# A change to a kernel

A Trainium2 kernel in raw Bass. Each change is traced through the code before it is run; then its result is given, and at the end why.

## The inputs

From the reference program:

~~~python
D_MODEL = 1024
BATCH = 1
SEQ = 256
DEPTH = 1
MEM_LEN = 256
HEAD_DIM = 64
N_HEADS = D_MODEL // HEAD_DIM
N_KV_GROUPS = 4
HEADS_PER_GROUP = N_HEADS // N_KV_GROUPS
CMP_BLOCK = 32
CMP_STRIDE = 16
SEL_BLOCK = 64
SEL_TOP_N = 16
WINDOW = 512
Q_BLOCK = 128
SEL_Q_CHUNK = 16
CONV_CH = D_MODEL
CONV_WIDTH = 31
X_HEADS = 4
X_HEAD_DIM = D_MODEL // X_HEADS
D_FF = int(math.ceil(8 * D_MODEL / 3 / 256)) * 256
REL_BUCKETS = 32
REL_MAX_DIST = 128
EPS = 1e-6
SPLIT_SIZES = (
    2 * CONV_CH,
    N_HEADS * HEAD_DIM,
    N_KV_GROUPS * HEAD_DIM,
    N_KV_GROUPS * HEAD_DIM,
    N_KV_GROUPS * HEAD_DIM,
    N_KV_GROUPS * HEAD_DIM,
    N_KV_GROUPS * HEAD_DIM,
    N_KV_GROUPS * HEAD_DIM,
    3 * N_HEADS,
    D_MODEL,
    D_MODEL,
)
N_IN = sum(SPLIT_SIZES)
SPLIT_POINTS = tuple(int(v) for v in np.cumsum(SPLIT_SIZES)[:-1])
D_MIX = D_MODEL
D_A = D_MIX // 2
D_B = D_MIX - D_A
A_GROUPS = 8
A_GROUP_DIM = D_A // A_GROUPS
CHUNK = 128
B_HEADS = 8
N_KEYS = 128
def setup_inputs(seed=0):
    out = dict(first_inputs(seed))
    for name, value in second_inputs(seed + 1).items():
        if name != "x":
            out[name + "_2"] = value
    return out
def setup_inputs(seed=0):
    import zlib
    import numpy as np
    out = dict(_drawn_inputs(seed))
    spreads = {}
    factors = {'norm_mix_g': 3.104,
     'conv_ln_g': 2.726,
     'norm_x_g': 6.649,
     'ln_v_g_2': 10.55,
     'ln_v_b_2': 9.861,
     'b_spatial_2': 10.412,
     'out_norm_a_g_2': 10.774,
     'out_norm_b_g_2': 10.305,
     'norm2_g_2': 9.936,
     'final_norm_g_2': 8.178,
     'conv_dw_b': 3.234,
     'conv_ln_b': 4.726,
     'norm_ffn_g': 4.305}
    for name, (base, spread) in spreads.items():
        noise = np.random.default_rng([zlib.crc32(name.encode()), seed]).standard_normal(out[name].shape)
        drawn = base * np.exp(spread * noise) if base else spread * noise
        out[name] = __import__('jax').numpy.asarray(drawn.astype(out[name].dtype))
    for name, factor in factors.items():
        out[name] = (out[name] * factor).astype(out[name].dtype)
    return out
~~~

## The kernel

This version passes the check below. Parts that the changes do not touch are left out, as marked.

~~~python
from contextlib import ExitStack
import math
import numpy as np
import concourse.bass as bass
from concourse import mybir
F32 = mybir.dt.float32
F32R = mybir.dt.float32r
U32 = mybir.dt.uint32
ALU = mybir.AluOpType
ACT = mybir.ActivationFunctionType
AX = mybir.AxisListType.X
P = 128
S = 256
TT = S // P
D = 1024
KC = D // P
RING = 4
# ... lines 18 to 20 left out
G, R, HD = 4, 4, 64
NH = G * R
# ... lines 23 to 26 left out
FC = 22
H2, HD2 = 8, 64
PH, TOPK, NK = 8, 16, 128
NEXP = 128
# ... lines 31 to 38 stand in the diff
HEADS_ALONE = (5, 10, 15)
GATE_UNITS = 16 - len(HEADS_ALONE)
PWOUT = [(0, 0), (0, 1), (0, 2), (1, 0), (0, 3), (1, 1), (0, 4), (1, 2), (0, 5), (1, 3), (0, 6), (1, 4), (0, 7), (1, 5), (1, 6), (1, 7)]
for _name, _n in STAGES:
# ... lines 43 to 45 left out
def build(nc, stream, xT_d, memT_d, cols_d, dw_d, onehot_d, relb_d, pos_d, w1_d, w2_d, ident_d, iota_d,
          lnv_d, rope_d, wsT_d, bs_d, lc_d, skT_d, fg_d, out_d):
    ctx = ExitStack()
    with ctx:
        def sb(name, shape, dt=F32):
            return ctx.enter_context(nc.sbuf_tensor(name, shape, dt))
        def sem(name):
            return ctx.enter_context(nc.semaphore(name))
        raw = sb("ring_raw", [P, RING, D])
        w_hi = sb("ring_hi", [P, RING, D], F32R)
        w_lo = sb("ring_lo", [P, RING, D], F32R)
# ... lines 57 to 62 left out
        ones = sb("ones_mean", [P, P])
# ... lines 64 to 71 left out
        def at(offset, *dims):
            n = int(np.prod(dims))
            v = arena[:, offset:offset + n]
            if len(dims) == 2:
                v = v.rearrange("p (a b) -> p a b", a=dims[0])
            elif len(dims) == 3:
                v = v.rearrange("p (a b c) -> p a b c", a=dims[0], b=dims[1])
            elif len(dims) == 4:
                v = v.rearrange("p (a b c d) -> p a b c d", a=dims[0], b=dims[1], c=dims[2])
            return v
        xT = at(0, KC, S)
        hf = at(2048, KC, S)
        sq = at(4096, KC, S)
        cacc = at(6144, KC, S)
        qT = at(8192, KC, S)
        kcT, vcT, ksT, kwT = (at(10240 + 512 * n, 2, S) for n in range(4))
        vrows = at(12288, TT, 512)
# ... lines 89 to 94 stand in the diff
        vx = at(25600, TT, D)
        vconv = at(27648, KC, CONV_W - 1 + S)
        prob = at(29936, 2, 800)
        dw = at(31536, KC, CONV_W)
# ... lines 99 to 102 left out
        gates = at(32194, 3, NH, TT)
# ... lines 104 to 106 left out
        gate = at(6144, 2, S)
        csum = at(2048, S)
        onehot = at(6144, 512)
        relb = at(6656, NH)
        brow = at(6688, 512)
# ... lines 112 to 114 left out
        ua, va = at(6144, TT, 512), at(7168, TT, 512)
# ... lines 116 to 150 left out
        row_hot = [[act_hot[:, j, :] for j in range(TB)], [std_hot[:, 0, :], std_hot[:, 1, :], ident[:], ones[:]]]
        fin = at(0, TT, D)
        fsq = at(2048, TT, D)
        fg = hot[:].rearrange("p q t i -> p (q t i)")
        bank = [ctx.enter_context(nc.psum_tensor(f"bank{b}", [P, 512], F32)) for b in range(8)]
        bias_d = nc.dram_tensor("bias_rows", [NH, 512], F32, kind="Internal")
        landed = [sem(f"unit_landed{s}") for s in range(RING)]
        hi_ready = sem("hi_ready")
        lo_ready = sem("lo_ready")
        unit_done = sem("unit_done")
# ... lines 161 to 167 stand in the diff
        norm_sq = sem("norm_sq")
        col_sum = sem("col_sum")
        col_std = sem("col_std")
        silu_done = sem("silu_done")
# ... lines 172 to 176 left out
        brow_done = sem("brow_done")
# ... lines 178 to 186 left out
        biased = sem("biased")
# ... lines 188 to 192 left out
        conv_sum = sem("conv_sum")
        conv_cent = sem("conv_cent")
        conv_sq = sem("conv_sq")
        csum_done = sem("csum_done")
# ... lines 197 to 201 left out
        conv_act = sem("conv_act")
# ... lines 203 to 238 left out
        ehid_hi = sem("ehid_hi")
        ehid_ready = sem("ehid_ready")
        fin_bank, fin_sq = sem("fin_bank"), sem("fin_sq")
        fin_out = sem("fin_out")
# ... lines 243 to 252 stand in the diff
        def gate_unit(hh):
            return None if hh in HEADS_ALONE else hh - sum(a < hh for a in HEADS_ALONE)
        def pwout_unit(kind, n):
            return U["pwout"] + PWOUT.index((kind, n))
# ... lines 257 to 261 left out
        def _(sp):
# ... lines 263 to 267 left out
            for half in range(2):
                c = slice(half * KC // 2, (half + 1) * KC // 2)
                sp.dma_start(hf[:, c, :], memT_d[:, c, :]).then_inc(mem_in[half], 16)
# ... lines 271 to 284 left out
        def _(pe):
            def take(b, name=None):
                if uses[b]:
                    pe.wait_ge(bank_free[b], uses[b])
                uses[b] += 1
                if name is not None:
                    filled[name] = (b, uses[b])
            def drained(*banks):
                for b in banks:
                    pe.wait_ge(bank_free[b], uses[b])
            def unit(u):
                pe.wait_ge(lo_ready, u + 1)
            def three(out, wh, wl, xh, xl, start, stop, **kw):
                pe.matmul(out, wh, xh, start=start, stop=False, **kw)
                pe.matmul(out, wh, xl, start=False, stop=False, **kw)
                return pe.matmul(out, wl, xh, start=False, stop=stop, **kw)
            def chunk_ready(k, c):
                pe.wait_ge(opnd_ready, READY[k] - KC + c + 1)
            def project_cols(u, b, name=None, first=None):
                s = u % RING
                unit(u)
                take(b, name)
                for c in range(KC):
                    c0 = slice(c * P, (c + 1) * P)
                    if first is not None:
                        chunk_ready(first, c)
                    m = three(bank[b][:, 0:S], w_hi[:, s, c0], w_lo[:, s, c0], a_hi[:, c, :], a_lo[:, c, :],
                              c == 0, c == KC - 1)
                m.then_inc(unit_done, 1)
            def project_rows(u0, b, name, first=None):
                for t in range(TT):
                    take(b + t, (name, t))
                for j in range(4):
                    row_unit(u0, j, b, first)
# ... lines 319 to 333 left out
            def operand(k):
                if k in FROM_PSUM:
                    drained(4, 5, 6, 7)
                else:
                    pe.wait_ge(opnd_ready, READY[k])
            def norm(k, b=3):
                take(b, ("norm", k))
                for c in range(KC):
                    pe.wait_ge(norm_sq, SQUARED[k] + c + 1 if k else 1)
                    m = pe.matmul(bank[b][:, 0:S], ones[:], sq[:, c, :], start=c == 0, stop=c == KC - 1)
                m.then_inc(norm_sum, 1)
            def norm_cols(k, b):
                take(b, ("cols", k))
                for c in range(KC):
                    pe.wait_ge(norm_sq, SQUARED[k] + c + 1)
                    for t in range(TT):
                        m = pe.matmul(bank[b][:, 2 * t:2 * t + 2], sq[:, c, t * P:(t + 1) * P], mean2[:, c, :],
                                      start=c == 0 and t == 0, stop=c == KC - 1, skip_group_check=True)
                m.then_inc(col_sum, 1)
            cj = 0
# ... lines 354 to 366 stand in the diff
                    cj += 1
            pe.wait_ge(w1_in, 16 * 9)
            for kv in range(2):
                pe.wait_ge(z_in[kv], 64)
                take(kv)
# ... lines 372 to 378 left out
            drained(0)
            take(2, "kcmp")
            pe.matmul(bank[2][:, 0:G * NCMP], w2[0:HD, 0, :], cmid[0:HD, 0, :], start=True, stop=True).then_inc(cmp_o, 1)
            drained(1)
            take(3, "vcmp")
# ... lines 384 to 387 left out
            drained(*range(8))
# ... lines 389 to 391 left out
            def nsa_scores(pair):
                for hh in (2 * pair, 2 * pair + 1):
                    for b in range(2):
                        take(2 * (hh % 2) + b, ("s", b, hh))
# ... lines 396 to 407 left out
            def nsa_transposes(hh):
                s = hh % 2
                pe.wait_ge(scaled, hh + 1)
                for b in range(2):
                    take(4 + b, ("pT", b, hh))
# ... lines 413 to 418 left out
            def nsa_values(pair):
                take(6, ("o", pair))
# ... lines 421 to 438 left out
            u = U["gates"]
            unit(u)
            for t in range(TT):
                t0 = slice(t * P, (t + 1) * P)
                take(4 + t, ("gates", t))
                for c in range(KC):
                    n0 = slice(c * P, c * P + 3 * NH)
                    o, s = bank[4 + t][:, 0:3 * NH], u % RING
# ... lines 447 to 450 left out
            project_rows(U["v"], 6, "v")
            drained(4, 5)
            def gate_slot(n):
                if gate_unit(n) is not None:
                    project_cols(U["gattn"] + gate_unit(n), 7, ("gate", gate_unit(n)))
            for pair in range(NH // 2):
                nsa_transposes(2 * pair)
                if pair + 1 < NH // 2:
                    nsa_scores(pair + 1)
                nsa_transposes(2 * pair + 1)
# ... lines 461 to 477 stand in the diff
                    for b in range(4):
                        take(b, (name, b))
                for c in range(KC):
# ... lines 481 to 486 left out
            for kind, n in PWOUT:
                u = pwout_unit(kind, n)
                if kind == 0:
                    project_cols(u, 4 + n % 4, ("pw", n), O_CONV if n == 0 else None)
# ... lines 491 to 493 left out
            def x_query(n):
                project_cols(U["xq"] + n, (4, 5, 0, 1, 4, 5, 4, 5)[n], ("xq", n), O_X if n == 0 else None)
            def x_scores(h):
                for k in range(2):
                    emptied(pe, ("xq", 2 * h + k))
                take(6, ("xs", h))
# ... lines 500 to 504 left out
            def x_transposes(h):
                pe.wait_ge(xs_scaled, h + 1)
                take(7, ("xpt", h))
# ... lines 508 to 512 left out
            def x_values(h):
                b0 = 4 if h else 2
                emptied(pe, ("xpt", h))
                drained(b0, b0 + 1)
                if h >= 2:
                    pe.wait_ge(xo_ready, 2 * h)
                for k in range(2):
                    d0 = h * XHD + k * P
                    for kt in range(2):
                        m = pe.matmul(bank[b0 + k][:, 0:S], vx[:, kt, d0:d0 + P], xpT[:, h % 2, kt * S:(kt + 1) * S],
                                      start=kt == 0, stop=kt == 1)
                    m.then_inc(xo_done, 1)
            def x_out(n):
                pe.wait_ge(xo_ready, max(n + 1, 2))
                xh, xl = (h_hi, h_lo) if n < 2 else (a_hi, a_lo)
                rows_out(U["xo"] + n, n, xh[:, n, :], xl[:, n, :], "xo", xo_bank)
            x_query(0)
            x_query(1)
            norm(N_X)
# ... lines 532 to 626 left out
            drained(6, 7)
# ... lines 628 to 659 left out
            def mix_transposes(half):
                pe.wait_ge(mix_ready, TT * (half + 1))
                drained(6, 7)
# ... lines 663 to 736 left out
            for t in range(TT):
                pe.wait_ge(routed, t + 1)
                take(6 + t, ("route", t))
# ... lines 740 to 755 left out
            u0 = U["expert_u"] + EARLY
# ... lines 757 to 784 left out
        def _(pool):
            pool.wait_ge(mem_in[0], 16)
            pool.dma_start(xT, xT_d).then_inc(x_in, 16)
            pool.dma_start(onehot[0:32], onehot_d).then_inc(onehot_in, 16)
            pool.dma_start(relb[0:32], relb_d).then_inc(onehot_in, 16)
# ... lines 790 to 792 left out
            pool.memset(ones[:], 1.0 / D).then_inc(init, 1)
            pool.memset(eps[:], EPS).then_inc(init, 1)
            pool.memset(vconv[:, :, 0:CONV_W - 1], 0.0).then_inc(init, 1)
            for kv in range(2):
                pool.memset(z[kv][:, G, :], 0.0).then_inc(pool_seq, 1)
            emptied(pool, "brow")
            pool.wait_ge(brow_sb, 1)
            pool.dma_start(bias_d.ap(), brow[0:NH]).then_inc(brow_out, 16)
# ... lines 801 to 812 left out
            for kv, (name, src) in enumerate((("kc", kcT), ("vc", vcT))):
# ... lines 814 to 820 left out
            for kv in range(2):
                pool.wait_ge(unit_done, U["uconv"] + 14 + 3 * kv)
                pool.dma_start(w1[:, kv, :, :].rearrange("p a b -> p (a b)"), w1_d[kv]).then_inc(w1_in, 16)
            for hh in range(NH):
# ... lines 825 to 827 left out
                for b in range(3):
                    for t in range(TT):
                        n0, n1 = [(0, P), (P, 384)][t] if b < 2 else (t * NCMP, (t + 1) * NCMP)
# ... lines 831 to 836 stand in the diff
                    if hh == after_head:
                        pool.wait_ge(taps, 2 * (CONV_W - 1) * (pair + 1))
                        if pair == 0:
                            pool.tensor_tensor(csum, cacc[:, 0, :], cacc[:, 1, :], ALU.add).then_inc(csum_seq, 1)
                        else:
                            pool.wait_ge(csum_seq, 2 * pair - 1)
                            pool.tensor_tensor(csum, csum, cacc[:, 2 * pair, :], ALU.add).then_inc(csum_seq, 1)
                            pool.wait_ge(csum_seq, 2 * pair)
                            ins = pool.tensor_tensor(csum, csum, cacc[:, 2 * pair + 1, :], ALU.add)
                            ins.then_inc(csum_seq if pair < 3 else csum_done, 1)
# ... lines 847 to 869 left out
            pool.dma_start(fg, fg_d.to_broadcast([P, D])).then_inc(fg_in, 16)
        @block.scalar
        def _(act):
            rounded, seq = [0], [0]
            def hi(u, slot):
# ... lines 875 to 877 left out
                act.activation(w_hi[:, slot, :], raw[:, slot, :], ACT.Copy).then_inc(hi_ready, 1)
            def hi_to(n):
                for u in range(rounded[0], min(n, UNITS)):
                    hi(u, u % RING)
                rounded[0] = max(rounded[0], n)
# ... lines 883 to 886 left out
            def from_unit(u):
                hi_to(u + RING)
                act.wait_ge(unit_done, u + 1)
            def copy_cols(name, n, dst, scale=1.0, func=ACT.Copy):
# ... lines 891 to 893 left out
            def copy_rows(name, first, dst, scale=1.0, func=ACT.Copy):
                from_unit(first + 3)
                for t in range(TT):
                    b, _ = filled[(name, t)]
                    act.activation(dst[t], bank[b][:, :], func, scale=scale).then_inc(bank_free[b], 1)
            def norm(k, b=3):
                act.wait_ge(norm_sum, k + 1)
                act.activation(std[:], bank[b][:, 0:S], ACT.Sqrt, bias=eps[:, 0:1]).then_inc(bank_free[b], 1)
            def squares(c):
                act.activation(sq[:, c, :], xT[:, c, :], ACT.Square).then_inc(norm_sq, 1)
            def residual_squares(name):
                for j in range(KC):
                    hi_to(U[name] + j + RING)
                    emptied(act, (name, j))
                    squares(j)
            def scaled_operand(k, gain):
                operand(k, lambda c: xT[:, c, :], lambda c: None, scale=lambda c: cols[:, gain, c:c + 1])
            def operand(k, source, ready, first=0, scale=None):
                hi_to(FIRST_USE[k] + RING - 1)
                act.wait_ge(unit_done, FIRST_USE[k]) if FIRST_USE[k] else None
                for c in range(KC):
                    ready(c)
                    act.activation(a_hi[:, c, :], source(c), ACT.Copy, scale=1.0 if scale is None else scale(c))\
                       .then_inc(opnd_hi, 1)
            def normed_operand(k, n):
                operand(k, lambda c: hf[:, c, :], lambda c: act.wait_ge(norm_out, KC * n + c + 1))
# ... lines 920 to 922 left out
            for half in range(2):
                act.wait_ge(mem_in[half], 16)
                for c in range(half * KC // 2, (half + 1) * KC // 2):
# ... lines 926 to 941 stand in the diff
                for j in range(2):
                    copy_cols(name, j, dst[:, j, :])
            def first_tap(c):
                act.activation(cacc[:, c, :], vconv[:, c, 0:S], ACT.Identity, bias=cols[:, CONV_B, c:c + 1], scale=dw[:, c, 0:1])\
                   .then_inc(first_taps, 1)
            for j in range(KC):
                from_unit(U["uconv"] + 2 * j + 1)
                if j >= 2:
                    emptied(act, ("uconv", 2 * (j - 2)))
                b, _ = filled[("uconv", 2 * j + 1)]
                act.activation(act2[:, j % 2, :], bank[b][:, 0:S], ACT.Sigmoid).then_inc(bank_free[b], 1)
                if j:
                    emptied(act, ("uconv", 2 * (j - 1)))
                    first_tap(j - 1)
            for j in range(8):
                if j == 1:
                    emptied(act, ("uconv", 2 * (KC - 1)))
                    first_tap(KC - 1)
                copy_cols("q", j, qT[:, j, :], scale=HD ** -0.5)
            for name, dst in (("ks", ksT), ("kw", kwT)):
                for j in range(2):
                    copy_cols(name, j, dst[:, j, :])
            for kv in range(2):
                act.wait_ge(cmp_h, kv + 1)
                r = slice(kv * HD, (kv + 1) * HD)
                after(act.activation(posterm[r, kv:kv + 1], bank[kv][r, G * NCMP:G * NCMP + 1], ACT.Copy))
# ... lines 968 to 970 left out
            for odd in range(2):
                r = slice(odd * HD, (odd + 1) * HD)
                k4 = bank[2][r, 0:G * NCMP].rearrange("p (a o n) -> p a o n", a=2, o=2)[:, :, odd, :]
                ins = act.activation(kcmp[r, :].rearrange("p (a n) -> p a n", a=2), k4, ACT.Copy)
            ins.then_inc(bank_free[2], 1)
            act.wait_ge(cmp_o, 2)
            act.activation(vcmp[0:NCMP], bank[3][0:NCMP, 0:2 * P].rearrange("p (a b) -> p a b", a=2), ACT.Copy)\
               .then_inc(bank_free[3], 1)
            def nsa_exp(hh):
                s = hh % 2
                act.wait_ge(biased, hh + 1)
# ... lines 982 to 988 left out
            from_unit(U["gates"])
            for t in range(TT):
                b, _ = filled[("gates", t)]
                act.activation(gates[:, :, :, t], bank[b][:, 0:3 * NH].rearrange("p (b h) -> p b h", b=3), ACT.Sigmoid)\
                   .then_inc(bank_free[b], 1)
            nsa_exp(0)
            hi_to(U["v"] + RING)
            nsa_exp(1)
            copy_rows("v", U["v"], [vrows[:, t, :] for t in range(TT)])
            def gate_copy(n, b=7):
                act.wait_ge(unit_done, U["gattn"] + n + 1)
                dst = gatt[:, n, :] if n < KC else gcon[:, n - KC, :]
                act.activation(dst, bank[b][:, 0:S], ACT.Copy).then_inc(bank_free[b], 1)
            def probs_out(hh):
# ... lines 1003 to 1006 left out
                for b in range(2):
                    act.activation(pT[:, s, b, :], bank[4 + b][:, :], ACT.Copy).then_inc(bank_free[4 + b], 1)
            def nsa_out(pair):
                act.wait_ge(attended, 2 * pair + 2)
                b, _ = filled[("o", pair)]
                act.activation(qT[:, pair, :], bank[b][:, 0:S], ACT.Copy).then_inc(bank_free[b], 1)
            for pair in range(NH // 2):
# ... lines 1014 to 1018 left out
                if gate_unit(2 * pair) is not None:
                    hi_to(U["gattn"] + gate_unit(2 * pair) + RING)
                probs_out(2 * pair + 1)
                if pair + 1 < NH // 2:
# ... lines 1023 to 1025 left out
                if pair + 1 < NH // 2:
                    nsa_exp(2 * pair + 3)
                if gate_unit(2 * pair + 1) is not None:
                    hi_to(U["gattn"] + gate_unit(2 * pair + 1) + RING)
            nsa_out(NH // 2 - 1)
            emptied(act, ("gate", KC - 1))
            act.activation(gatt, gatt, ACT.Sigmoid).then_inc(gate_sig, 1)
            v = gcon[:, 0:GATE_UNITS - KC, :]
            emptied(act, ("gate", GATE_UNITS - 1))
            act.activation(v, v, ACT.Sigmoid).then_inc(gate_sig, 1)
# ... lines 1036 to 1056 stand in the diff
                    k = n + 2 if kind == 1 else i - 1
                    act.wait_ge(y_ready, k + 1)
                    if k >= 2:
                        act.wait_ge(unit_done, pwout_unit(1, k - 2) + 1)
                    act.activation(h_hi[:, k % 2, :], hf[:, k, :], ACT.Copy).then_inc(opnd_hi, 1)
            def tail_operand(name, k, gain, released):
                act.wait_ge(unit_done, FIRST_USE[k] - 1)
                for c in range(KC):
                    emptied(act, (name, c // 2))
                    if c == released:
                        act.wait_ge(unit_done, FIRST_USE[k])
                    act.activation(a_hi[:, c, :], xT[:, c, :], ACT.Copy, scale=cols[:, gain, c:c + 1]).then_inc(opnd_hi, 1)
                for c in range(KC):
                    squares(c)
            tail_operand("wout", O_X, G_X, None)
# ... lines 1072 to 1080 left out
            def x_copy(h):
# ... lines 1082 to 1084 left out
                act.activation(xpT[:, h % 2, :], bank[7][:, :], ACT.Copy).then_inc(bank_free[7], 1)
            def x_hi(h):
                for k in range(2):
# ... lines 1088 to 1090 left out
                    act.activation(dst[:, c, :], bank[(4 if h else 2) + k][:, 0:S], ACT.Copy).then_inc(opnd_hi, 1)
            q0, o0 = U["xq"] + RING + 1, U["xo"] + RING + 1
            hi_to(q0 + 1)
            norm(N_X)
            hi_to(q0 + 2)
            x_exp(0)
            hi_to(q0 + 4)
            x_copy(0)
            x_exp(1)
            hi_to(q0 + 5)
            x_hi(0)
            hi_to(q0 + 6)
            x_copy(1)
            x_exp(2)
            hi_to(o0)
# ... lines 1106 to 1108 left out
            hi_to(o0 + 1)
            x_hi(2)
            hi_to(o0 + 2)
            x_copy(3)
            hi_to(o0 + 3)
            x_hi(3)
            hi_to(U["ffn"] + RING - 1)
            tail_operand("xo", O_FFN, G_FFN, KC - 1)
            u0 = U["ffn"]
# ... lines 1118 to 1120 left out
            def ffn_hi(par, f):
                act.wait_ge(ffn_prod, f + 1)
                act.activation(h_hi[:, par, :], act2[:, par, :], ACT.Copy).then_inc(hid_hi, 1)
            n0 = base["ffn"]
            hi(u0 + RING - 1, (u0 + RING - 1) % RING)
            emptied(act, ("xq", 7))
            norm(N_FFN)
# ... lines 1128 to 1141 left out
            hi_to(u + RING)
            ffn_silu(1, n0[2] + 1 + f // 2)
            hi_to(u + 1 + RING)
            ffn_hi(1, f)
            hi_to(U["va"] + RING - 1)
            tail_operand("ffn", O_2, G_BOTH, None)
            hi_to(U["va"] + 3 + RING)
# ... lines 1149 to 1164 left out
            def rotated_copies(n):
                for half in range(2):
                    act.wait_ge(qk_t, 2 * n + half + 1)
                    act.activation(qk2T[:, n, 2 * half:2 * half + 2, :].rearrange("p a b -> p (a b)"), bank[6 + half][:, :],
                                   ACT.Copy).then_inc(bank_free[6 + half], 1)
# ... lines 1170 to 1179 left out
            def probs_copy(h):
                b = 6 + h % 2
                act.wait_ge(p2t, h + 1)
                act.activation(pT2[:, h, :], bank[b][:, :], ACT.Copy).then_inc(bank_free[b], 1)
# ... lines 1184 to 1286 left out
            def fin_squares(t):
                for half in range(2):
                    ins = act.activation(fsq[:, t, half * 512:(half + 1) * 512], bank[2 * t + half][:, :], ACT.Square,
                                         accum_out=sums[:, t, half:half + 1])
                ins.then_inc(fin_sq, 1)
            def fin_std(t):
                act.wait_ge(stat_ready, TT + 3 + t)
                act.activation(rinv[:, 0, t:t + 1], rinv[:, 0, t:t + 1], ACT.Sqrt, bias=eps[:, 0:1], scale=1.0 / D).then_inc(stat_std, 1)
# ... lines 1295 to 1301 left out
        def _(dve):
# ... lines 1303 to 1307 left out
            def lo_to(n):
                for u in range(split_done[0], min(n, UNITS)):
                    lo(u, u % RING)
                split_done[0] = max(split_done[0], n)
# ... lines 1312 to 1321 left out
            def normed(n, gain, dst):
                rstd(("norm", n))
                for c in range(KC):
                    dve.scalar_tensor_tensor(dst[:, c, :], xT[:, c, :], cols[:, gain, c:c + 1], std[:], ALU.mult, ALU.mult)\
                       .then_inc(norm_out, 1)
            def scaled_rest(k, gain):
                lo_to(FIRST_USE[k] + RING - 1)
                for c in range(KC):
                    dve.wait_ge(opnd_hi, KC * k + c + 1)
                    dve.scalar_tensor_tensor(a_lo[:, c, :], xT[:, c, :], cols[:, gain, c:c + 1], a_hi[:, c, :].bitcast(F32),
                                             ALU.mult, ALU.subtract).then_inc(opnd_ready, 1)
            def operand_rest(k, source):
                lo_to(FIRST_USE[k] + RING - 1)
                h0 = KC * k
                for c in range(KC):
                    dve.wait_ge(opnd_hi, h0 + c + 1)
                    dve.tensor_tensor(a_lo[:, c, :], source(c), a_hi[:, c, :].bitcast(F32), ALU.subtract)\
                       .then_inc(opnd_ready, 1)
            def residual(name):
                for j in range(KC):
                    from_unit(U[name] + j)
                    b, _ = filled[(name, j)]
                    dve.tensor_tensor(xT[:, j, :], bank[b][:, 0:S], xT[:, j, :], ALU.add).then_inc(bank_free[b], 1)
# ... lines 1345 to 1352 left out
            dve.wait_ge(onehot_in, 32)
            dve.memset(brow[0:NH, 0:S], NEG).then_inc(brow_sb, 1)
            dve.wait_ge(consts_in, 48)
# ... lines 1356 to 1362 stand in the diff
            dve.wait_ge(brow_out, 16)
            def glu(j):
                dve.wait_ge(unit_done, U["uconv"] + 2 * j + 2)
                emptied(dve, ("uconv", 2 * j + 1))
                b, _ = filled[("uconv", 2 * j)]
                dve.tensor_tensor(vconv[:, j, CONV_W - 1:], bank[b][:, 0:S], act2[:, j % 2, :], ALU.mult)\
                   .then_inc(bank_free[b], 1)
                emptied(dve, ("uconv", 2 * j))
# ... lines 1371 to 1384 left out
            for u in range(U["kc"], U["gates"]):
                lo_to(u + RING)
                j = u - U["uconv"] - 2
                if 0 <= j < 2 * KC and j % 2 == 0:
                    glu(j // 2)
                if u >= U["uconv"] + 6:
                    some_taps(4)
            def nsa_bias(hh):
# ... lines 1393 to 1414 left out
                dve.tensor_scalar(mx[:, s, :], mx[:, s, :], -1.0, None, ALU.mult).then_inc(biased, 1)
            def nsa_scale(hh):
# ... lines 1417 to 1421 left out
                dve.tensor_tensor(r3, r3, gates[:, :, hh, :], ALU.mult).then_inc(scale_ready, 1)
            some_taps(22)
            lo_to(U["gates"] + RING)
# ... lines 1425 to 1429 left out
            for t in range(TT):
                emptied(dve, ("gates", t))
# ... lines 1432 to 1438 left out
            for pair in range(NH // 2):
                if pair + 1 < NH // 2:
                    nsa_bias(2 * pair + 2)
                    nsa_bias(2 * pair + 3)
                if gate_unit(2 * pair) is not None:
                    lo_to(U["gattn"] + gate_unit(2 * pair) + RING)
                if pair + 1 < NH // 2:
                    nsa_scale(2 * pair + 2)
                some_taps(6)
                if pair + 1 < NH // 2:
                    nsa_scale(2 * pair + 3)
                if gate_unit(2 * pair + 1) is not None:
                    lo_to(U["gattn"] + gate_unit(2 * pair + 1) + RING)
                some_taps(6)
            some_taps(KC * (CONV_W - 1))
            dve.wait_ge(conv_sum, 1)
# ... lines 1455 to 1472 stand in the diff
                dve.wait_ge(gate_sig, 2 if j < GATE_UNITS - KC else 3)
                b, _ = filled[("pw", j)]
                dve.tensor_tensor(cacc[:, j, :], bank[b][:, 0:S], gcon[:, j, :], ALU.mult).then_inc(bank_free[b], 1)
                emptied(dve, ("pw", j))
                dve.tensor_tensor(hf[:, j, :], cacc[:, j, :], qT[:, j, :], ALU.add).then_inc(y_ready, 1)
            def mixed_rest(j):
                dve.wait_ge(opnd_hi, KC * O_Y + j + 1)
# ... lines 1480 to 1490 left out
            def add_bank(name, b, landed_bank, units):
# ... lines 1492 to 1495 left out
                v = xT[:, 2 * b:2 * b + 2, :].rearrange("p a b -> p (a b)")
                dve.tensor_tensor(v, v, bank[b][:, :], ALU.add).then_inc(bank_free[b], 1)
            def rest_bank(name, b, k, gain):
                emptied(dve, (name, b))
                for c in (2 * b, 2 * b + 1):
                    dve.wait_ge(opnd_hi, KC * k + c + 1)
                    dve.scalar_tensor_tensor(a_lo[:, c, :], xT[:, c, :], cols[:, gain, c:c + 1], a_hi[:, c, :].bitcast(F32),
                                             ALU.mult, ALU.subtract).then_inc(opnd_ready, 1)
            def tail_rest(name, landed_bank, k, gain):
                lo_to(FIRST_USE[k] + RING - 1)
                add_bank(name, 0, landed_bank, FIRST_USE[k])
                add_bank(name, 1, landed_bank, FIRST_USE[k])
                rest_bank(name, 0, k, gain)
                add_bank(name, 2, landed_bank, FIRST_USE[k])
                rest_bank(name, 1, k, gain)
                add_bank(name, 3, landed_bank, FIRST_USE[k])
                rest_bank(name, 2, k, gain)
                rest_bank(name, 3, k, gain)
            tail_rest("wout", wout_bank, O_X, G_X)
            lo_to(U["xq"] + 1 + RING)
            rstd(("norm", N_X))
            def x_evict(j):
                from_unit(U["xq"] + j)
                b, _ = filled[("xq", j)]
# ... lines 1520 to 1531 left out
            def x_lo(h):
                for k in range(2):
                    c = 2 * h + k
                    dve.wait_ge(opnd_hi, KC * O_XO + c + 1)
# ... lines 1536 to 1541 left out
            lo_to(U["xq"] + 3 + RING)
# ... lines 1543 to 1546 left out
            lo_to(U["xq"] + 5 + RING)
            x_inverse(1)
            x_evict(5)
            lo_to(U["xq"] + 6 + RING)
# ... lines 1551 to 1553 left out
            lo_to(U["xq"] + 7 + RING)
            x_inverse(2)
            x_evict(7)
            lo_to(U["xo"] + RING)
            lo_to(U["xo"] + 1 + RING)
# ... lines 1559 to 1561 left out
            lo_to(U["xo"] + 2 + RING)
# ... lines 1563 to 1573 left out
            def ffn_gate(u, par, f, n):
# ... lines 1575 to 1579 left out
                dve.tensor_tensor(act2[:, par, :], gate[:, par, :], act2[:, par, :], ALU.mult).then_inc(ffn_prod, 1)
# ... lines 1581 to 1632 left out
            for t in range(TT):
# ... lines 1634 to 1636 left out
                dve.tensor_tensor(va[:, t, :], va[:, t, :], lnv[:, 1, :], ALU.add).then_inc(ln2, 1)
# ... lines 1638 to 1705 left out
            def mix_lo(half):
                for c in range(4):
                    k = 4 * half + c
                    dve.wait_ge(opnd_hi, KC * O_MIX2 + (k // 2 + 1) * 2)
# ... lines 1710 to 1829 left out
            u0 = U["expert_u"] + EARLY
# ... lines 1831 to 1861 left out
def c_units(w):
    k, n = w.shape
    return w.reshape(KC, P, n // P, P).transpose(2, 1, 0, 3).reshape(n // P, P, D)
def r_units(w):
    return w.reshape(4, 2, P, 512).transpose(0, 2, 1, 3).reshape(4, P, D)
# ... lines 1867 to 1873 left out
def kernel(**inputs):
# ... lines 1875 to 1880 left out
    cut = np.cumsum([2 * D, NH * HD] + [G * HD] * 6 + [3 * NH, D, D])
    wu, wq, wkc, wvc, wks, wvs, wkw, wvw, wg, wgc, wga = np.split(w, cut[:-1], axis=1)
    glu = np.stack([wu[:, :D].reshape(D, KC, P), wu[:, D:].reshape(D, KC, P)], axis=2).reshape(D, 2 * D)
    wg = wg.reshape(D, 3, NH)[:, [1, 2, 0]][:, :, heads].reshape(D, 3 * NH)
    gates = np.concatenate([wg, np.zeros((D, P - 3 * NH), np.float32)], axis=1)
    xkv, fin, fout = a["xkv_w"][0], a["ffn_in_w"][0], a["ffn_out_w"][0]
    F = FC * P
    fa, fb, fd = c_units(fin[:, :F]), c_units(fin[:, F:]), fout.reshape(FC, P, D)
    ffn = [fa[0], fb[0]]
    for f in range(1, FC):
        ffn += [fa[f], fb[f], fd[f - 1]]
    ffn.append(fd[FC - 1])
    pw, wout = c_units(a["conv_pw_w"][0][:, feats]), a["w_out"][0][feats].reshape(KC, P, D)
    w2i = a["w_in_2"][0]
# ... lines 1895 to 1903 stand in the diff
    cols = np.stack([chunks(v)[:, :, 0] for v in (
        a["norm_mix_g"][0], a["norm_x_g"][0], a["norm_ffn_g"][0], a["final_norm_g"], a["norm1_g_2"][0], a["norm2_g_2"][0],
        a["conv_dw_b"][0], a["conv_ln_g"][0], a["conv_ln_b"][0],
        np.concatenate([a["out_norm_a_g_2"][0], a["out_norm_b_g_2"][0]]))], axis=1)
    onehot = np.zeros((32, 512), np.float32)
    m = np.arange(S)
    onehot[distance_buckets(), m] = 1.0
# ... lines 1911 to 1916 left out
    host = {
        "stream": stream, "xT": chunks(a["x"][0].T), "memT": chunks(a["mem"][0].T), "cols": cols,
        "dw": chunks(a["conv_dw_w"][0].T), "onehot": onehot, "relb": a["rel_bias"][:, heads],
# ... lines 1920 to 1930 left out
    out = nc.dram_tensor("out_rows", (S, D), F32, kind="ExternalOutput").ap()
    build(nc, *args, out)
    r = run_bass_kernel_spmd(nc, [arrays], core_ids=[0])
    return r.results[0]["out_rows"].reshape(1, S, D)
~~~

## The check

Each version is built for the chip and then run in the instruction-level simulator with its race detector on. The run must end, and the outputs must be finite and agree with the reference within bounds. A version can fail by a data race, a semaphore race, a deadlock, NaN or inf, wrong values, a read of memory that it has not written, or a refusal by the build. The simulator fills memory that was never written with NaN and refuses most reads of bytes that still belong to an earlier tile.

## Change 1, to the kernel above

~~~diff
--- before.py
+++ after.py
@@ -31,8 +31,8 @@
 EARLY = NEXP // 2
 TB = 4
 BLOCKS = S // TB
-STAGES = [("xk", 8), ("xv", 8), ("kc", 2), ("vc", 2), ("uconv", 16), ("q", 8), ("ks", 2), ("kw", 2), ("gates", 1), ("v", 4),
-          ("gattn", 8), ("gconv", 8), ("pwout", 16), ("xq", 8), ("xo", 8),
+STAGES = [("xk", 8), ("kc", 2), ("vc", 2), ("uconv", 16), ("q", 8), ("ks", 2), ("kw", 2), ("gates", 1), ("v", 4),
+          ("gattn", 8), ("gconv", 8), ("xv", 8), ("pwout", 16), ("xq", 8), ("xo", 8),
           ("ffn", 3 * FC), ("va", 4), ("q2", 4), ("k2", 4), ("ua", 4), ("v2", 4), ("wout2", 8),
           ("wq2", 2 * PH), ("expert_u", NEXP), ("expert_v", NEXP)]
 FIRST, UNITS = {}, 0
@@ -89,6 +89,7 @@
         gcon = at(13312, KC, S)
         gatt = at(15360, KC, S)
         bias = at(17408, NH, 384)
+        mem2 = at(17408, KC, S)
         w1 = at(13312, 2, CMP_BLOCK // 2, HD)
         z = [at(15360, G + 1, S), at(29936, G + 1, S)]
         kx = at(23552, KC, S)
@@ -161,7 +162,7 @@
         bank_free = [sem(f"bank_free{b}") for b in range(8)]
         act_seq, dve_seq, pool_seq = sem("act_seq"), sem("dve_seq"), sem("pool_seq")
         consts_in, const2_in, lnv_in = sem("consts_in"), sem("const2_in"), sem("lnv_in")
-        x_in, mem_in = sem("x_in"), [sem("mem_first"), sem("mem_second")]
+        x_in, mem2_in, mem_in = sem("x_in"), sem("mem_reloaded"), [sem("mem_first"), sem("mem_second")]
         onehot_in = sem("onehot_in")
         w1_in = sem("w1_in")
         init = sem("init")
@@ -243,10 +244,10 @@
         fg_in = sem("fg_in")
         stored = sem("stored")
         U = FIRST
-        (O_MEM, O_MIX, O_CONV, O_Y, O_X, O_XO, O_FFN, O_2, O_MIX2, O_PEER, O_EXP) = range(11)
-        FIRST_USE = [U[n] for n in ("xk", "kc", "pwout", "pwout", "xq", "xo", "ffn", "va", "wout2", "wq2", "expert_u")]
+        (O_MEM, O_MIX, O_XV, O_CONV, O_Y, O_X, O_XO, O_FFN, O_2, O_MIX2, O_PEER, O_EXP) = range(12)
+        FIRST_USE = [U[n] for n in ("xk", "kc", "xv", "pwout", "pwout", "xq", "xo", "ffn", "va", "wout2", "wq2", "expert_u")]
         FROM_PSUM = (O_Y, O_XO, O_MIX2)
-        READY = [KC * (k + 1 - sum(f < k for f in FROM_PSUM)) for k in range(11)]
+        READY = [KC * (k + 1 - sum(f < k for f in FROM_PSUM)) for k in range(12)]
         (N_MIX, N_X, N_FFN, N_2, N_PEER) = range(5)
         SQUARED = [1 + KC * (k - 1) for k in range(6)]
         uses, filled, base = [0] * 8, {}, {}
@@ -354,13 +355,13 @@
             for n in range(8):
                 project_cols(U["xk"] + n, 4 + cj % 4, ("xk", n), O_MEM if n == 0 else None)
                 cj += 1
-            pe.wait_ge(onehot_in, 32)
-            take(2, "brow")
-            pe.matmul(bank[2][0:NH, :], relb[0:32], onehot[0:32], start=True, stop=True).then_inc(brow_done, 1)
-            pe.wait_ge(init, 2)
-            norm(N_MIX)
-            project_rows(U["xv"], 0, "xv0")
-            project_rows(U["xv"] + 4, 2, "xv1")
+                if n == 2:
+                    pe.wait_ge(onehot_in, 32)
+                    take(2, "brow")
+                    pe.matmul(bank[2][0:NH, :], relb[0:32], onehot[0:32], start=True, stop=True).then_inc(brow_done, 1)
+                if n == 4:
+                    pe.wait_ge(init, 2)
+                    norm(N_MIX)
             for name in ("kc", "vc", "uconv", "q", "ks", "kw"):
                 for n in range(dict(STAGES)[name]):
                     project_cols(U[name] + n, 4 + cj % 4, (name, n), O_MIX if (name, n) == ("kc", 0) else None)
@@ -461,17 +462,20 @@
                 gate_slot(2 * pair)
                 nsa_values(pair)
                 gate_slot(2 * pair + 1)
-            pe.wait_ge(csum_done, 1)
-            drained(0, 1)
-            pe.matmul(bank[0][:, 0:S], ones[:], csum, start=True, stop=True).then_inc(conv_sum, 1)
             for n in range(GATE_UNITS, 16):
+                project_cols(U["gattn"] + n, 5 + n - GATE_UNITS, ("gate", n))
+                if n == GATE_UNITS:
+                    pe.wait_ge(csum_done, 1)
+                    drained(0)
+                    pe.matmul(bank[0][:, 0:S], ones[:], csum, start=True, stop=True).then_inc(conv_sum, 1)
                 if n == GATE_UNITS + 1:
                     take(1, "cvar")
                     for c in range(KC):
                         pe.wait_ge(conv_sq, c + 1)
                         m = pe.matmul(bank[1][:, 0:S], ones[:], hf[:, c, :], start=c == 0, stop=c == KC - 1)
                     m.then_inc(conv_var, 1)
-                project_cols(U["gattn"] + n, 5 + n - GATE_UNITS, ("gate", n))
+            project_rows(U["xv"], 2, "xv0", O_XV)
+            project_rows(U["xv"] + 4, 4, "xv1")
             def rows_out(u, n, xh, xl, name, landed_bank):
                 unit(u)
                 if n == 0:
@@ -831,6 +835,9 @@
                         v = prob[:, s, 384 * b + n0:384 * b + n1]
                         ins = pool.tensor_scalar(v, v, rinv[:, s, 2 * b + t:2 * b + t + 1], 1.0, ALU.mult, ALU.mult)
                 ins.then_inc(scaled, 1)
+                if hh == NH - 1:
+                    pool.wait_ge(biased, NH)
+                    pool.dma_start(mem2, memT_d).then_inc(mem2_in, 16)
                 if s and hh // 2 + 2 < NH // 2:
                     bias_rows(hh // 2 + 2)
                 for pair, after_head in enumerate((1, 2, 11, NH - 1)):
@@ -926,16 +933,17 @@
                     act.activation(a_hi[:, c, :], hf[:, c, :], ACT.Copy).then_inc(opnd_hi, 1)
                 hi_to(half + 1)
             hi_to(RING - 1)
-            act.wait_ge(x_in, 16)
-            act.activation(sq, xT, ACT.Square).then_inc(norm_sq, 1)
             for j in range(8):
                 copy_cols("xk", j, kx[:, j, :])
-            act.wait_ge(brow_done, 1)
-            act.activation(brow[0:NH, S:2 * S], bank[2][0:NH, 0:S], ACT.Copy).then_inc(bank_free[2], 1)
-            act.wait_ge(init, 2)
-            norm(N_MIX)
-            for half in range(2):
-                copy_rows(f"xv{half}", U["xv"] + 4 * half, [vx[:, t, half * 512:(half + 1) * 512] for t in range(TT)])
+                if j == 0:
+                    act.wait_ge(x_in, 16)
+                    act.activation(sq, xT, ACT.Square).then_inc(norm_sq, 1)
+                if j == 2:
+                    act.wait_ge(brow_done, 1)
+                    act.activation(brow[0:NH, S:2 * S], bank[2][0:NH, 0:S], ACT.Copy).then_inc(bank_free[2], 1)
+                if j == 4:
+                    act.wait_ge(init, 2)
+                    norm(N_MIX)
             act.wait_ge(consts_in, 48)
             normed_operand(O_MIX, 0)
             for name, dst in (("kc", kcT), ("vc", vcT)):
@@ -1036,21 +1044,26 @@
             def late_gate(n):
                 hi_to(U["gattn"] + n + RING)
                 gate_copy(n, 5 + n - GATE_UNITS)
+            late_gate(GATE_UNITS)
             for c in range(KC):
                 act.wait_ge(conv_cent, c + 1)
                 act.activation(hf[:, c, :], cacc[:, c, :], ACT.Square).then_inc(conv_sq, 1)
-            late_gate(GATE_UNITS)
+            late_gate(GATE_UNITS + 1)
             act.wait_ge(conv_var, 1)
             act.activation(std[:], bank[1][:, 0:S], ACT.Sqrt, bias=eps[:, 0:1]).then_inc(bank_free[1], 1)
+            late_gate(GATE_UNITS + 2)
+            operand(O_XV, lambda c: mem2[:, c, :], lambda c: act.wait_ge(mem2_in, 16))
+            hi_to(U["xv"] + RING)
             for c in range(KC):
                 act.wait_ge(conv_ln, c + 1)
                 act.activation(sq[:, c, :], hf[:, c, :], ACT.Silu, bias=cols[:, CONV_LNB, c:c + 1]).then_inc(conv_act, 1)
-            late_gate(GATE_UNITS + 1)
-            operand(O_CONV, lambda c: sq[:, c, :], lambda c: act.wait_ge(conv_act, c + 1))
-            late_gate(GATE_UNITS + 2)
+            hi_to(U["xv"] + 2 + RING)
             v = gcon[:, GATE_UNITS - KC:KC, :]
             emptied(act, ("gate", 15))
             act.activation(v, v, ACT.Sigmoid).then_inc(gate_sig, 1)
+            for half in range(2):
+                copy_rows(f"xv{half}", U["xv"] + 4 * half, [vx[:, t, half * 512:(half + 1) * 512] for t in range(TT)])
+            operand(O_CONV, lambda c: sq[:, c, :], lambda c: act.wait_ge(conv_act, c + 1))
             for i, (kind, n) in enumerate(PWOUT):
                 hi_to(U["pwout"] + i + RING)
                 if kind == 1 and n + 2 < KC or i == 1 or i == 2:
@@ -1356,7 +1369,7 @@
             dve.tensor_tensor(cols[:, G_BOTH, :], cols[:, G_FINAL, :], cols[:, G_NORM1, :], ALU.mult)
             dve.memset(mean2[:, :, 0], 1.0 / D)
             dve.scalar_tensor_tensor(mean2[:, :, 1], cols[:, G_FINAL, :], 1.0 / D, cols[:, G_FINAL, :], ALU.mult, ALU.mult)
-            lo_to(U["xv"] + RING)
+            lo_to(U["xk"] + 5 + RING)
             normed(N_MIX, G_MIX, hf)
             operand_rest(O_MIX, lambda c: hf[:, c, :])
             dve.wait_ge(init, 3)
@@ -1455,18 +1468,19 @@
             dve.wait_ge(taps, KC * (CONV_W - 1))
             for c in range(KC):
                 dve.tensor_tensor(cacc[:, c, :], cacc[:, c, :], bank[0][:, 0:S], ALU.subtract).then_inc(conv_cent, 1)
-            lo_to(U["gattn"] + GATE_UNITS + RING)
+            lo_to(U["gattn"] + GATE_UNITS + 1 + RING)
             dve.wait_ge(conv_var, 1)
             rstd("cvar")
+            lo_to(U["gattn"] + GATE_UNITS + 2 + RING)
+            operand_rest(O_XV, lambda c: mem2[:, c, :])
             for c in range(KC):
                 dve.scalar_tensor_tensor(hf[:, c, :], cacc[:, c, :], cols[:, CONV_LNG, c:c + 1], std[:], ALU.mult, ALU.mult)\
                    .then_inc(conv_ln, 1)
-            lo_to(U["gattn"] + GATE_UNITS + 1 + RING)
-            operand_rest(O_CONV, lambda c: sq[:, c, :])
-            lo_to(U["gattn"] + GATE_UNITS + 2 + RING)
+            lo_to(U["xv"] + 2 + RING)
             dve.wait_ge(gate_sig, 1)
             emptied(dve, ("o", KC - 1))
             dve.tensor_tensor(qT, qT, gatt, ALU.mult)
+            operand_rest(O_CONV, lambda c: sq[:, c, :])
             def mixed_chunk(j):
                 lo_to(pwout_unit(0, j) + RING)
                 dve.wait_ge(unit_done, pwout_unit(0, j) + 1)
@@ -1895,9 +1909,10 @@
     eu = a["expert_u_2"][0].reshape(NEXP, P, KC, P).transpose(0, 3, 2, 1).reshape(NEXP, P, D)
     ev = a["expert_v_2"][0].reshape(NEXP, P, D)
     stream = np.concatenate([
-        c_units(xkv[:, :D]), r_units(xkv[:, D:D + 512]), r_units(xkv[:, D + 512:]), c_units(wkc), c_units(wvc),
+        c_units(xkv[:, :D]), c_units(wkc), c_units(wvc),
         c_units(glu), c_units(wq[:, feats]), c_units(wks), c_units(wkw), c_units(gates),
         r_units(np.concatenate([wvs, wvw], axis=1)), c_units(wga[:, feats]), c_units(wgc[:, feats]),
+        r_units(xkv[:, D:D + 512]), r_units(xkv[:, D + 512:]),
         np.stack([(pw, wout)[kind][n] for kind, n in PWOUT]), c_units(a["xq_w"][0]), a["xo_w"][0].reshape(KC, P, D),
         np.stack(ffn)] + [r_units(w2i[:, 512 * n:512 * (n + 1)]) for n in (1, 2, 3, 0, 4)] + [
         a["w_out_2"][0].reshape(KC, P, D), c_units(a["w_query_2"][0]), eu, ev])
~~~

### Trace

1. The hunks, in order.
- STAGES moves `xv` (8 units) behind `gconv`.
- `mem2 = at(17408, KC, S)` is a new view over `bias`.
- `mem2_in` is a new semaphore.
- O_XV=2 is inserted; FIRST_USE and READY grow to 12.
- PE start: the brow matmul (bank 2) follows xk 2 and the norm (bank 3) follows xk 4.
- PE late: the gates move around `conv_sum`/`cvar`, and the xv rows go to banks 2,3 and 4,5.
- Pool reloads mem after head 15.
- ACT start and ACT/DVE conv phase are reordered; `lo_to` bounds change.
- The host stream is reordered.

2. Stream against stages. The new stages run xk, kc, vc, uconv, q, ks, kw, gates, v, gattn, gconv, xv, pwout. The host concatenates `xkv[:, :D]`, wkc, wvc, glu, wq, wks, wkw, gates, [wvs,wvw], wga, wgc, two `r_units` of xkv, then PWOUT. The counts are 8,2,2,16,8,2,2,1,4,8,8,4+4,16. They match unit for unit.

3. Operand numbering. FIRST_USE has twelve names in the order of the O_ names. READY[2]=24, READY[3]=32, READY[4]=40, and READY[5]=8*(6-1)=40 because O_Y is from PSUM. ACT issues MEM, MIX, XV, CONV, then Y. `opnd_hi` passes 16 before XV, and DVE waits 8*2+c+1=17..24. CONV waits 25..32, and O_Y starts at 33. Printed users are symbolic.

4. Start, PE/ACT cycle? PE does xk 0,1,2, brow, xk 3,4, norm. ACT copies xk 0, then Square with `norm_sq`=1, so PE's norm wait at n=4 has its source ahead. ACT at j=2 waits `brow_done`, which PE issues right after xk 2 once `onehot_in` is 32; that needs only Pool's DMAs. ACT at j=4 waits for `norm_sum`, which PE issues after xk 4 and before xk 5. `ones` and `eps` are covered by `init`≥2 on both engines. No cycle.

5. Does DVE starve PE at the start? `lo_to(U["xk"]+5+RING)`=lo_to(9) splits units 0..8. Unit 8 reuses slot 0, so unit 4 must be done. ACT's copy helper is left out; `from_unit(5)` would round unit 8 at j=5, after its norm at j=4, which depends only on PE after xk 4. DVE then waits for bank 3's release, already issued. PE's xk 5..7 have lo parts. `operand_rest(O_MIX)` calls lo_to(11); unit 10 needs unit 6 done, which PE reaches. The old bound `U["xv"]+RING` would now name a late unit, and it is replaced.

6. hf held mem and `normed(N_MIX, G_MIX, hf)` overwrites it. Readers of mem there are ACT's O_MEM roundings and DVE's own remainder, which must precede xk 0 because PE takes `chunk_ready(O_MEM)`. bank_free[3] comes after ACT's norm, later than those roundings. a_hi is safe too: ACT waits for unit_done 8 before O_MIX.

7. Removed early bank uses. Banks 0 and 1 lose one use; `take(kv)` then has uses 0 and no wait, correct for a first use. Bank 2 has brow only, so "kcmp" waits for 1. Bank 3 has norm only. All counts come from `uses`, not constants.

8. mem2 bytes: 17408..19456 elements, inside bias 17408..23552 and below kx at 23552. The new DMA follows `pool.wait_ge(biased, NH)`. `biased` is incremented by the last op of `nsa_bias(hh)`, and Vector work is FIFO; that op negates `mx`, at the end of the chain that uses the bias. DVE reaches nsa_bias(15) in pair 6, so Pool cannot hang. ACT's O_XV waits for `mem2_in` 16, the full increment, sufficient as the Trainium skill says of DMA completion ("Why a DMA increments its semaphore by 16"). DVE reads mem2 only behind `opnd_hi`, which follows. Later users of 17408 lie in left-out lines.

9. PE late order: gate 13 on bank 5, conv_sum on bank 0, gate 14 on bank 6, cvar on bank 1, gate 15 on bank 7, then xv. Is dropping `drained(1)` safe? Bank 1 is first written after `take(1, "cvar")`, which waits for the same count. Bank 0 keeps `drained(0)`. Its DVE reads end before `conv_cent`, PE waits for eight `conv_sq`, and wout reaches bank 0 only later. Ordered.

10. Ring in that phase. Heads 5,10,15 are alone, so head 14 has gate unit 12 and both engines have parts through gattn+15. ACT late_gate(13) rounds gattn+16, needing unit 12. It copies bank 5, then waits `conv_cent`, which needs conv_sum, issued after gate 13. late_gate(14) rounds gattn+17, needing unit 13. DVE `lo_to(gattn+18)` matches that. ACT then takes conv_var and the sqrt; late_gate(15) rounds gattn+18=xv+2, needing unit 14. DVE's next lo_to(gattn+19) matches. PE's gate 15 depends on none of these except cvar. No cycle.

11. csum aliases hf chunk 0. ACT's squares write hf only after `conv_cent`, which DVE issues after `conv_sum`, so the matmul has finished with csum. mem is not in hf this time, so conv_ln's write of hf does not touch O_XV's source.

12. O_XV operand: ACT waits for unit_done U["xv"], hence every gate matmul has read a_hi/a_lo. DVE writes a_lo behind opnd_hi. `hi_to(xv+4)` supplies xv+3, needing xv-1 done. ACT then waits on conv_ln, which DVE issues after its XV remainder, itself fed by ACT's earlier roundings.

13. Middle and last xv units. After Silu, ACT `hi_to(xv+6)` rounds xv+4, xv+5, needing xv, xv+1 done; DVE had lo through xv+2 then. DVE `lo_to(xv+6)` starts with xv+3, already rounded, and goes on. copy_rows xv0 calls hi_to(xv+7), then waits for unit xv+3. xv1 calls hi_to(xv+11); xv+10 needs xv+6 done. DVE is inside `operand_rest(O_CONV)`, lo_to(pwout+3)=xv+11, supplying xv+6 and xv+7. DVE's `gate_sig` 1 and "o" 7 waits were met earlier. This streams through.

14. O_CONV's a_hi: ACT waits for unit_done pwout, all eight xv units. sq is written by Silu behind `conv_act` eight times. hf is rewritten by mixed_chunk only after DVE saw opnd_hi for CONV, following Silu's reads.

15. Banks: xv0 waits for the last scores' release on 2,3; xv1 for pT 15 on 4 and gate 13 on 5. pw 0 on bank 4 and pw 1 on bank 5 wait for ACT's xv1 copies. wout takes 2,3 after the xv0 copies. `gate_sig` still reaches 3 before mixed chunk 5.

16. vx 25600..27648 meets no printed alias (kx ends at 25600, vconv starts at 27648). ACT fills it before PE can take banks 4 and 5 for pw, hence before x_values.

17. Riskiest new access: the reload into mem2 over bias, closed by `pool.wait_ge(biased, NH)` and `act.wait_ge(mem2_in, 16)`. The interleaved ring waits form no cycle. Left-out reuse of 17408 and the semaphore total are the residual doubts. A pass is the forecast.

Verdict before the run: it passes the check (chance of passing: 80 in 100).

### Result

The version passed the check. It also gave the right result on a Trainium2 chip.

## Why change 1 passed

A near version deadlocked:

~~~text
DeadlockException: Deadlock detected!
simulate(): machine quiescent with 7 timeline(s) still parked — deadlock:
  Core 0: ACT waits for PE, PE waits for ACT.
  The program has branches, so an instruction said to be still to come may never run.
  Core 0: ACT is stuck at I-7303 (Activation, kernel.py:1074): unit_done (Sem106) is 72 and must be >= 73. PE I-2441 (Matmult, kernel.py:301) would add 1, but comes 25 instructions after I-2416, where PE is stuck; 126 more instructions would add to it.
[cut]
~~~

From that version to this one:

~~~diff
--- before.py
+++ after.py
@@ -467,5 +467,5 @@
                 if n == GATE_UNITS:
                     pe.wait_ge(csum_done, 1)
-                    take(0)
+                    drained(0)
                     pe.matmul(bank[0][:, 0:S], ones[:], csum, start=True, stop=True).then_inc(conv_sum, 1)
                 if n == GATE_UNITS + 1:
~~~

The easiest place to break was bank 0's borrowed write for `conv_sum`. In the printed code `take(0)` would raise `uses[0]`, so every later wait on bank 0 expects one more `bank_free[0]` increment. The reader of this matmul, DVE's subtraction from `bank[0][:, 0:S]`, increments `conv_cent` only. `drained(0)` waits for the earlier releases and adds no use.

The near version differs in that line alone. Summing STAGES puts `pwout` at unit 69. `unit_done` 72 means that its first three units, all of kind 0, are finished. The next is `(1, 0)`, the first output unit, for which PE takes banks 0 to 3. PE likely waits there on `bank_free[0]`; the message prints I-2416 but not its semaphore. ACT's wait for 73 fits `act.wait_ge(unit_done, pwout_unit(1, k - 2) + 1)` at k = 2, since 72 + 1 = 73. So each waits for the other.

Without a release, bank 0 is still protected: DVE's eight reads lead to `conv_cent`, ACT's squares to `conv_sq`, and PE waits for all eight in `cvar` before the output units. The deciding rule, that each counted use needs a release if a later wait on that bank expects it, comes from the code.

The trace in hindsight. The forecast was right. Step 9 was decisive: it kept `drained(0)` and traced bank 0's readers through `conv_cent` and `conv_sq` to PE. It did not say that counting this use would demand a release that nobody gives, which is what the near version shows. Steps 10 and 13 recount correctly: `gattn+18` is `xv+2`, and `xv+10` needs `xv+6`. Steps 5, 6 and 8 rested partly on left-out lines: the copy helper, the first operand's remainder and the reads of `bias`. The simulator pass settles for that run the open doubts on reuse of 17408 and on the semaphore total; the chip result is a separate one and was right.

To carry over. When a move touches a matmul that borrows a PSUM bank, check whether its wait helper also counts a use, and whether the reader of that result increments that bank's release semaphore; if it does not, trace another chain from the read to the bank's next write.
